# A change to a kernel

A Trainium2 kernel in raw Bass. Each change is traced through the code before it is run; then its result is given, and at the end why.

## The inputs

From the reference program:

~~~python
D_MODEL = 1024
BATCH = 1
SEQ = 512
DEPTH = 1
GDN_HEADS = 4
GDN_HEAD_DIM = 128
GDN_WIDTH = GDN_HEADS * GDN_HEAD_DIM
CONV_WIDTH = 4
GDN_CHUNK = 64
DSA_HEADS = 4
DSA_HEAD_DIM = 128
DSA_WIDTH = DSA_HEADS * DSA_HEAD_DIM
Q_RANK = 256
KV_RANK = 256
IDX_HEADS = 16
IDX_DIM = 64
IDX_TOPK_MAX = 256
Q_BLOCK = 128
REL_BUCKETS = 32
REL_MAX_DIST = 1024
PEER_HEADS = 8
PEER_KEYS = 128
PEER_EXPERTS = PEER_KEYS * PEER_KEYS
PEER_KEY_DIM = 256
PEER_TOPK = 16
PEER_BLOCK = 128
MIX_WIDTH = GDN_WIDTH + DSA_WIDTH
IN_SPLIT_SIZES = (GDN_WIDTH, GDN_WIDTH, GDN_WIDTH, GDN_WIDTH, GDN_HEADS, GDN_HEADS,
                  Q_RANK, KV_RANK, IDX_DIM, IDX_HEADS)
IN_WIDTH = sum(IN_SPLIT_SIZES)
EPS = 1e-6
F32 = jnp.float32
kernel_name = "hybrid_gdn_dsa_peer_block"
_drawn_inputs = setup_inputs
def setup_inputs(seed: int = 0) -> dict:
    key = jax.random.key(seed)
    ks = jax.random.split(key, 24)
    nrm = lambda k, shape, s: jax.random.normal(k, shape, F32) * s
    gain = lambda k, shape: 1.0 + 0.02 * jax.random.normal(k, shape, F32)
    dt = jnp.exp(jax.random.uniform(ks[4], (DEPTH, GDN_HEADS), F32, math.log(1e-3), math.log(1e-1)))
    return {
        "x": nrm(ks[0], (BATCH, SEQ, D_MODEL), 1.0),
        "ln1_g": gain(ks[1], (DEPTH, D_MODEL)),
        "w_in": nrm(ks[2], (DEPTH, D_MODEL, IN_WIDTH), D_MODEL ** -0.5),
        "conv_w": nrm(ks[3], (DEPTH, CONV_WIDTH, 3 * GDN_WIDTH), CONV_WIDTH ** -0.5),
        "a_log": jnp.log(jax.random.uniform(ks[5], (DEPTH, GDN_HEADS), F32, 1.0, 16.0)),
        "dt_bias": dt + jnp.log(-jnp.expm1(-dt)),
        "gdn_norm_g": gain(ks[6], (DEPTH, GDN_HEAD_DIM)),
        "q_norm_g": gain(ks[7], (DEPTH, Q_RANK)),
        "kv_norm_g": gain(ks[8], (DEPTH, KV_RANK)),
        "w_q_up": nrm(ks[9], (DEPTH, Q_RANK, DSA_WIDTH), Q_RANK ** -0.5),
        "w_qidx_up": nrm(ks[10], (DEPTH, Q_RANK, IDX_HEADS * IDX_DIM), Q_RANK ** -0.5),
        "w_kv_up": nrm(ks[11], (DEPTH, KV_RANK, 2 * DSA_WIDTH), KV_RANK ** -0.5),
        "idx_ln_g": gain(ks[12], (DEPTH, IDX_DIM)),
        "idx_ln_b": nrm(ks[13], (DEPTH, IDX_DIM), 0.02),
        "w_out": nrm(ks[14], (DEPTH, MIX_WIDTH, D_MODEL), MIX_WIDTH ** -0.5),
        "ln2_g": gain(ks[15], (DEPTH, D_MODEL)),
        "peer_w_query": nrm(ks[16], (DEPTH, D_MODEL, PEER_HEADS * PEER_KEY_DIM), D_MODEL ** -0.5),
        "peer_sub_keys_1": nrm(ks[17], (DEPTH, PEER_HEADS, PEER_KEYS, PEER_KEY_DIM // 2), (PEER_KEY_DIM // 2) ** -0.5),
        "peer_sub_keys_2": nrm(ks[18], (DEPTH, PEER_HEADS, PEER_KEYS, PEER_KEY_DIM // 2), (PEER_KEY_DIM // 2) ** -0.5),
        "peer_u": nrm(ks[19], (DEPTH, PEER_EXPERTS, D_MODEL), D_MODEL ** -0.5),
        "peer_v": nrm(ks[20], (DEPTH, PEER_EXPERTS, D_MODEL), PEER_HEADS ** -0.5),
        "rel_bias": nrm(ks[21], (REL_BUCKETS, DSA_HEADS), 0.5),
        "final_g": gain(ks[22], (D_MODEL,)),
    }
def setup_inputs(seed=0):
    import zlib
    import numpy as np
    out = dict(_drawn_inputs(seed))
    spreads = {}
    factors = {'gdn_norm_g': 21.178,
     'q_norm_g': 3.041,
     'kv_norm_g': 5.239,
     'idx_ln_g': 3.426,
     'idx_ln_b': 3.719,
     'final_g': 7.969,
     'ln2_g': 7.972}
    for name, (base, spread) in spreads.items():
        noise = np.random.default_rng([zlib.crc32(name.encode()), seed]).standard_normal(out[name].shape)
        drawn = base * np.exp(spread * noise) if base else spread * noise
        out[name] = __import__('jax').numpy.asarray(drawn.astype(out[name].dtype))
    for name, factor in factors.items():
        out[name] = (out[name] * factor).astype(out[name].dtype)
    return out
~~~

## The kernel

This version passes the check below. Parts that the changes do not touch are left out, as marked.

~~~python
from contextlib import ExitStack
import math
import numpy as np
import concourse.bass as bass
from concourse import mybir
F32 = mybir.dt.float32
F32R = mybir.dt.float32r
U32 = mybir.dt.uint32
BF16 = mybir.dt.bfloat16
F16 = mybir.dt.float16
GATE_SCALE = 2.0 ** 15
ACT = mybir.ActivationFunctionType
ALU = mybir.AluOpType
AX = mybir.AxisListType
P = 128
T = 512
NB = T // P
D = 1024
DC = D // P
H = 4
CONV = 4
CHUNK = 64
NCH = T // CHUNK
RANK = 256
IH, IDIM = 16, 64
TOPK = 128
BUCKETS = 32
# ... lines 28 to 33 left out
OWN = NB - 1
EARLY_DOTS = 104
DENSE = NB - 1
TD = DENSE * P
# ... lines 38 to 40 left out
NEG = -1e30
TAKEN = -3.0e38
OUT_OF_REACH = -2.0e38
C_ID, C_ONES, C_CUM, C_SAME, C_HALF0, C_ANTI, C_IOTA, C_CENTRE, C_CHUNKS = 0, 1, 2, 3, 4, 6, 7, 8, 9
# ... lines 45 to 51 stand in the diff
STARTS_OF = tuple(sum((b - a) * w for a, b, w in CAND_ROWS[:k]) for k in range(len(CAND_ROWS)))
CANDS = sum((b - a) * w for a, b, w in CAND_ROWS)
def constants():
    r, c = np.arange(P)[:, None], np.arange(P)[None, :]
    same = r // CHUNK == c // CHUNK
    t = np.zeros((P, C_N, P), np.float32)
    t[:, C_ID] = r == c
    t[:, C_ONES] = 1
    t[:, C_CUM] = same & (r <= c)
    t[:, C_SAME] = same
    t[:, C_HALF0] = (r < CHUNK) & (c >= 0)
    t[:, C_HALF0 + 1] = (r >= CHUNK) & (c >= 0)
# ... lines 64 to 66 left out
    chunk = t[:, C_CHUNKS:].reshape(P, -1, CHUNK)
    r, c = r % CHUNK, c[:, :CHUNK]
    chunk[:, K_ID] = r == c
    chunk[:, K_FAR] = FAR * (c >= r)
    chunk[:, K_NEAR] = -FAR * (c < r)
    chunk[:, K_CUM] = r <= c
    for level in range(LEVELS):
        w = 1 << level
        low = lambda r, c: (r // (2 * w) == c // (2 * w)) & (r // w % 2 == 1) & (c // w % 2 == 0)
        if level == 0:
            chunk[:, K_M0] = low(r, c)
        chunk[:, K_MT + level] = low(c, r)
    t[:, C_CHUNKS:] = chunk.reshape(P, -1, P)
    return t.reshape(P, C_N * P)
def bucket_rows():
    dist = T - 1 - np.arange(T + P)
    n = np.maximum(dist, 0)
    exact = BUCKETS // 2
    nf = np.maximum(n, 1).astype(np.float32)
    large = exact + (np.log(nf / np.float32(exact)) / np.float32(math.log(1024 / exact))
                     * np.float32(BUCKETS - exact)).astype(np.int32)
    b = np.where(n < exact, n, np.minimum(large, BUCKETS - 1))
# ... lines 89 to 94 left out
class Tables:
    def __init__(self, nc, outer):
        self.nc = nc
        self.held = []
        self.bank = [outer.enter_context(nc.psum_tensor(f"bank{i}", [P, T], F32)) for i in range(6)]
        self.pair = outer.enter_context(nc.psum_tensor("bank67", [P, 2 * T], F32))
        self.bank += [self.pair[:, k * T:(k + 1) * T] for k in range(2)]
        self.cst = outer.enter_context(nc.sbuf_tensor("cst", [P, C_N * P], F32))
        self.vec = outer.enter_context(nc.sbuf_tensor("vec", [P, V_N], F32))
# ... lines 104 to 110 left out
    def c(self, k, n=1):
        return self.cst[:, k * P:(k + n) * P]
    def chunk(self, k, n=1):
        return self.cst[:, C_CHUNKS * P + k * CHUNK:C_CHUNKS * P + (k + n) * CHUNK]
    def per_block(self, k):
        return self.chunk(k).unsqueeze(1).to_broadcast([P, NB, CHUNK])
def blocks(ap):
    return ap.rearrange("p (b c) -> p b c", b=NB)
def in_stage(t, a, x, proj, conv, hi, lo, x_hi, x_lo, sq, spare, parts):
# ... lines 120 to 138 left out
    bank = lambda i: t.bank[i % 4]
    with nc.Block() as block:
# ... lines 141 to 155 left out
        def _(act):
            f = nc.scalar.activation
            def split(i):
# ... lines 159 to 161 left out
                f(whi[:, i % 2, :], raw[:, i % 2, :], ACT.Copy).then_inc(w_high, 1)
            def store(i):
                act.wait_ge(summed, i + 1)
                f(dest(i), bank(i)[:], ACT.Copy).then_inc(stored, 1)
            def highs(cs):
                for c in cs:
                    act.wait_ge(normed, c + 1)
                    f(hi[:, c, :], slots[c], ACT.Copy).then_inc(high, 1)
# ... lines 170 to 187 left out
            for c in range(DC):
                if c % 2 == 0:
                    act.wait_ge(arrived[c // 2], 16)
                f(x_hi[:, c, :], x[:, c, :], ACT.Copy, scale=weight(c)).then_inc(rough_high, 1)
# ... lines 192 to 220 left out
        def _(dve):
            tt, stt = nc.vector.tensor_tensor, nc.vector.scalar_tensor_tensor
            def w_rest(i):
                dve.wait_ge(w_high, i + 1)
                tt(wlo[:, i % 2, :], raw[:, i % 2, :], whi[:, i % 2, :].bitcast(F32), ALU.subtract).then_inc(w_low, 1)
# ... lines 226 to 245 left out
            for c in range(DC):
                dve.wait_ge(rough_high, c + 1)
                stt(x_lo[:, c, :], x[:, c, :], weight(c), x_hi[:, c, :].bitcast(F32),
                    ALU.mult, ALU.subtract).then_inc(rough_low, 1)
# ... lines 250 to 278 left out
        def _(pool):
            for c in range(DC):
                pool.wait_ge(high, c + 1)
                nc.gpsimd.tensor_tensor(lo[:, c, :], slots[c], hi[:, c, :].bitcast(F32), ALU.subtract).then_inc(low, 1)
# ... lines 283 to 321 left out
class Tail:
    OUT, LEAD, N = DC, 4, DC + 2 * PH
    def __init__(self, t, x, mix, hi, lo, x_hi, x_lo, qy, raw, whi, wlo, inv, w_out, w_query, u, u_hi, u_lo, ahead):
        self.t, self.x, self.mix, self.hi, self.lo, self.x_hi, self.x_lo = t, x, mix, hi, lo, x_hi, x_lo
# ... lines 326 to 347 left out
    def split(self, act, i):
# ... lines 349 to 351 left out
        self.t.nc.scalar.activation(self.whi[:, i % 2, :], self.raw[:, i % 2, :], ACT.Copy).then_inc(self.w_high, 1)
    def delta_part(self, act, c):
        self.t.nc.scalar.activation(self.hi[:, c, :], self.mix[:, c, :], ACT.Copy).then_inc(self.delta_high, 1)
    def scalar(self, act):
        f, v = self.t.nc.scalar.activation, self.t.vec
        def highs(cs):
            for c in cs:
                act.wait_ge(self.normed, c + 1)
                f(self.hi[:, c, :], self.y[:, c, :], ACT.Copy).then_inc(self.high, 1)
        def store(q):
            act.wait_ge(self.summed, self.OUT + q + 1)
            f(self.qy[:, q, :], self.bank(self.OUT + q)[:], ACT.Copy).then_inc(self.q_stored, 1)
        for c in range(self.OUT):
            self.split(act, c + 2)
            act.wait_ge(self.out_stored, c + 1)
            f(self.x_hi[:, c, :], self.x[:, c, :], ACT.Copy, scale=self.gain(c)).then_inc(self.x_high, 1)
# ... lines 368 to 381 left out
        for e in range(2):
            act.wait_ge(self.u_in[e], 16)
            f(self.u_hi[:, e, :], self.u[:, e, :], ACT.Copy).then_inc(self.u_high, 1)
        for q in (2 * PH - 2, 2 * PH - 1):
            store(q)
    def vector(self, dve):
        tt, stt = self.t.nc.vector.tensor_tensor, self.t.nc.vector.scalar_tensor_tensor
        def w_rest(i):
            s = i % 2
            dve.wait_ge(self.w_high, i + 1)
            tt(self.wlo[:, s, :], self.raw[:, s, :], self.whi[:, s, :].bitcast(F32), ALU.subtract).then_inc(self.w_low, 1)
# ... lines 393 to 398 left out
        for c in range(self.OUT):
# ... lines 400 to 403 left out
            stt(self.x_lo[:, c, :], self.x[:, c, :], self.gain(c), self.x_hi[:, c, :].bitcast(F32),
                ALU.mult, ALU.subtract).then_inc(self.x_low, 1)
# ... lines 406 to 419 left out
        for e in range(2):
            dve.wait_ge(self.u_high, e + 1)
            tt(self.u_lo[:, e, :], self.u[:, e, :], self.u_hi[:, e, :].bitcast(F32), ALU.subtract).then_inc(self.u_low, 1)
    def first_rest(self, pool, i):
        pool.wait_ge(self.w_high, i + 1)
        self.t.nc.gpsimd.tensor_tensor(self.wlo[:, i, :], self.raw[:, i, :], self.whi[:, i, :].bitcast(F32),
                                       ALU.subtract).then_inc(self.w_low_first, 1)
    def delta_rest(self, pool, c):
        pool.wait_ge(self.delta_high, c + 1)
        self.t.nc.gpsimd.tensor_tensor(self.lo[:, c, :], self.mix[:, c, :], self.hi[:, c, :].bitcast(F32),
                                       ALU.subtract).then_inc(self.delta_low, 1)
    def unit_rest(self, pool, c, cols):
        self.t.nc.gpsimd.tensor_tensor(self.lo[:, c, cols], self.mix[:, c, cols], self.hi[:, c, cols].bitcast(F32),
                                       ALU.subtract).then_inc(self.unit_low, 1)
    def gpsimd(self, pool):
# ... lines 435 to 443 left out
        for c in range(DC):
            pool.wait_ge(self.high, c + 1)
            tt(self.lo[:, c, :], self.y[:, c, :], self.hi[:, c, :].bitcast(F32), ALU.subtract).then_inc(self.low, 1)
    def products(self, pe, i, cs):
        mm, s, bank = self.t.nc.tensor.matmul, i % 2, self.bank(i)
        if cs[0] == 0:
            pe.wait_ge(self.w_low_first, i + 1)
        for c in cs:
# ... lines 452 to 454 left out
            elif i == 0 and c == H:
                pe.wait_ge(self.unit_low, NB * H)
            mm(bank[:], self.whi[:, s, w], self.hi[:, c, :], start=c == 0, stop=False)
            mm(bank[:], self.whi[:, s, w], self.lo[:, c, :], start=False, stop=False)
# ... lines 459 to 461 left out
    def grouped(self, pe, i):
        mm, s, bank = self.t.nc.tensor.matmul, i % 2, self.bank(i)
        early = self.OUT <= i < self.OUT + self.LEAD
        high, low = (self.x_hi, self.x_lo) if early else (self.hi, self.lo)
# ... lines 466 to 493 left out
                pe.wait_ge(self.acc, DC - 1)
                self.t.nc.tensor.matmul(self.t.bank[6][:], self.t.c(C_ONES), self.y[:, 0, :],
                                        start=True, stop=True).then_inc(self.added, 1)
def mixer_stage(t, proj, conv, mix, hi, lo, qy, raw, front, tail, first_tiles, a_in):
# ... lines 498 to 504 stand in the diff
    s.update({n: t.sem("dsa_" + n) for n in (
        "wqi", "wq", "wkv", "rel", "w_idx", "up", "up_out", "strip", "strip_s", "strip_out",
        "bias", "summed_bias", "dots", "relu", "weighed", "score", "fenced", "masked", "logits", "peak", "exp", "prob",
        "prob_t", "turned", "pv", "mixed")})
# ... lines 509 to 521 left out
    units = [(b, h) for b in range(NB) for h in range(H)]
# ... lines 523 to 525 left out
    UNIT_BEST = {u: (3, 13 + u, 14 + u) for u in range(3)}
    with ExitStack() as ctx:
        def sb(name, shape):
            return ctx.enter_context(nc.sbuf_tensor("gdn_" + name, shape, F32))
        keyed, sq = qy[:, 0:2 * H], qy[:, 2 * H:4 * H]
# ... lines 531 to 536 stand in the diff
        up_q, mt_u = raw[:, 0:H], raw[:, H:2 * H]
        qeg, x_w = front[:, 0:H], front[:, H:2 * H]
        rel = sb("rel", [BUCKETS, H])
        w_idx = sb("w_idx", [P, NB, IH])
# ... lines 541 to 543 left out
        HALF = NB * CHUNK
        half0, half1 = slice(0, HALF), slice(HALF, 2 * HALF)
        halves = (slice(0, CHUNK), slice(CHUNK, P))
        square = [slice(b * CHUNK, (b + 1) * CHUNK) for b in range(NB)]
        kbg, kdec, vb = keyed[:, 0:H], keyed[:, H:2 * H], conv[:, 2 * H:3 * H]
# ... lines 549 to 555 stand in the diff
        keys_i = proj[:, KI0, PAD:PAD + T]
        sm = [small[:, i, :] for i in range(16)]
        xa, nx, z, u1, lnu, eq, rat, sp_, g, ebb, beta, gcol, eg_col, egam, beg, ea = sm
        g_neg = nx
# ... lines 560 to 583 left out
        def by_block(ap, width=P):
            return lambda h: ap.rearrange("p (b h) -> p b h", h=H)[:, :, h:h + 1].to_broadcast([P, NB, width])
        with nc.Block() as block:
            @block.sync
            def _(sp):
# ... lines 589 to 592 left out
                for h in range(H):
                    sp.dma_start(a_in["strip"][h:h + 1], strip[h:h + 1].unsqueeze(1).to_broadcast([1, COPIES, W])).then_inc(s["strip_out"], 16)
# ... lines 595 to 605 left out
                sp.wait_ge(s["up_out"], NUP)
                for i in range(tail.N):
                    tail.load(sp, i)
                sp.wait_ge(tail.summed, tail.OUT + tail.LEAD)
# ... lines 610 to 615 stand in the diff
                    pool.wait_ge(s["weighed"], q + 1)
                    if i > 1:
                        pool.wait_ge(s["score"], q)
                    first = relu_row(q - 1) if i == 1 else score[b]
                    nc.gpsimd.tensor_tensor(score[b][:, 0:S], first[:, 0:S], relu_row(q)[:, 0:S],
                                            ALU.add).then_inc(s["score"], 2 if i == 1 else 1)
                for b in range(1, NB):
# ... lines 623 to 628 left out
                def sum_bias(b):
                    S, o = (b + 1) * P, (NB - 1 - b) * P
# ... lines 631 to 638 left out
                for u, (b, h) in enumerate(units):
# ... lines 640 to 643 left out
                    tail.unit_rest(pool, H + h, slice(b * P, (b + 1) * P))
                    if u == 5:
                        tail.first_rest(pool, 0)
                    if 6 <= u < 10:
                        pool.wait_ge(s["peak"], u - 1)
                        tail.delta_rest(pool, u - 6)
                    if u == 10:
                        tail.first_rest(pool, 1)
                tail.gpsimd(pool)
            @block.vector
            def _(dve):
                chain = [0]
                def link(ins):
                    chain[0] += 1
                    ins.then_inc(s["chain"], 1)
                    dve.wait_ge(s["chain"], chain[0])
                tt_, ts = nc.vector.tensor_tensor, nc.vector.tensor_scalar
                stt = nc.vector.scalar_tensor_tensor
                def take_best(b, k0, k1):
                    sc = score[b][:, 0:(b + 1) * P]
                    for k in range(k0, k1):
# ... lines 665 to 668 left out
                        if k == ROUNDS - 1:
                            ts(sc, sc, TAKEN, NEG, ALU.not_equal, ALU.mult).then_inc(s["masked"], 1)
                dve.wait_ge(s["ab_t"], 1)
                link(nc.vector.tensor_copy(ab[:], blocks(t.bank[7][:])[:, :, IDIM:IDIM + 8]))
                r3 = lambda ap: ap.rearrange("p (b h) -> p b h", h=H)
                link(tt_(r3(xa), ab[:, :, 0:H], v[:, V_DTB:V_DTB + H].unsqueeze(1).to_broadcast([P, NB, H]), ALU.add))
                link(ts(nx, xa, -1.0, None, ALU.mult))
                tt_(nx, nx, xa, ALU.min).then_inc(s["ab"], 1)
                ts(w_idx[:], blocks(t.bank[7][:])[:, :, IDIM + 8:IDIM + 8 + IH], IH ** -0.5 * IDIM ** -0.5, None,
# ... lines 678 to 681 left out
                ts(u1, z, 1.0, None, ALU.add).then_inc(s["u1"], 1)
                dve.wait_ge(s["u1"], 1)
                link(ts(eq, u1, 1.0, None, ALU.is_equal))
                link(stt(rat, u1, -1.0, eq, ALU.add, ALU.add))
                link(nc.vector.reciprocal(rat, rat))
                link(tt_(rat, rat, z, ALU.mult))
                dve.wait_ge(s["log"], 1)
                link(tt_(lnu, lnu, eq, ALU.add))
                link(tt_(rat, rat, lnu, ALU.mult))
                link(stt(sp_, xa, 0.0, rat, ALU.max, ALU.add))
                tt_(r3(g_neg), r3(sp_), ea[:, 0:H].unsqueeze(1).to_broadcast([P, NB, H]), ALU.mult).then_inc(s["chain"], 1)
# ... lines 693 to 698 stand in the diff
                nc.vector.tensor_copy(strip[:, 0:T], t.bank[0][0:H, :]).then_inc(s["strip_s"], 1)
                nc.vector.memset(strip[:, T:W], NEG).then_inc(s["strip_s"], 1)
                dve.wait_ge(s["cums"], 1)
                nc.vector.tensor_copy(gcol, t.bank[6][:, 0:16]).then_inc(s["g_col"], 1)
                dve.wait_ge(s["g_col"], 1)
                link(tt_(egam, t.bank[6][:, 16:32], gcol, ALU.subtract))
                nc.vector.tensor_copy(ghalf[:], t.bank[6][:, 32:64].rearrange("p (a b) -> p a b", a=2)).then_inc(s["g_col"], 1)
# ... lines 706 to 713 stand in the diff
                    dve.wait_ge(s["at"], h + 1)
                    link(tt_(blocks(tt[:, h, :]), blocks(at[:, h, half0]), t.per_block(K_MT), ALU.mult))
                    tt_(blocks(tt[:, h, :]), t.per_block(K_ID), blocks(tt[:, h, :]), ALU.subtract).then_inc(s["prep"], 1)
                def norm_latents():
                    for i in range(4):
                        dve.wait_ge(s["linv"], i // 2 + 1)
                        stt(latent[i], latent[i], v[:, V_QN + i:V_QN + i + 1], log_inv[i // 2],
                            ALU.mult, ALU.mult).then_inc(s["latents"], 1)
                    dve.wait_ge(s["linv"], 3)
# ... lines 723 to 736 stand in the diff
                        norm_latents()
                    dve.wait_ge(s["exp3"], 3 * (h + 1))
                    tt_(qeg[:, h, :], qk[:, h, :], eg, ALU.mult)
                    link(tt_(blocks(dn), blocks(dn), by_block(beta, CHUNK)(h), ALU.mult))
                    dve.wait_ge(s["kk"], h + 1)
                    tt_(am[h % 2], t.bank[3][:, half1], dn, ALU.mult).then_inc(s["a"], 1)
                    tt_(attn[:, h, half0], t.bank[3][:, half0], dt, ALU.mult).then_inc(s["qk"], 1)
# ... lines 744 to 746 left out
                def level_mask(level, h):
                    if level > 1:
                        dve.wait_ge(s["x"], H * (level - 2) + h + 1)
                    tt_(blocks(mt[:, h, :]), blocks(at[:, h, half0]), t.per_block(K_MT + level),
# ... lines 751 to 753 left out
                for level in range(1, LEVELS):
# ... lines 755 to 757 left out
                    for h in range(H):
                        dve.wait_ge(s["tx"], H * (level - 1) + h + 1)
                        both = slice(0, T) if level < LEVELS - 1 else half1
                        tt_(pair[:, h, both], pair[:, h, both], t.bank[4 + h][:, both], ALU.subtract).then_inc(s["level"], 1)
# ... lines 762 to 766 left out
                states, vn, dec = (tmp[:, 0, :], tmp[:, 3, :]), tmp[:, 1, :], tmp[:, 2, :]
# ... lines 768 to 770 left out
                u4 = mt_u.rearrange("p h (b c) -> p h b c", b=NB)
                for n in range(NCH):
                    b, rows = n // 2, slice(CHUNK * (n % 2), CHUNK * (n % 2) + CHUNK)
                    state, after = states[n % 2], states[(n + 1) % 2]
                    dve.wait_ge(s["ws"], n + 1)
                    tt_(vn[rows, :].rearrange("p (h c) -> p h c", h=H), u4[rows, :, b, :],
                        t.bank[4][rows, :].rearrange("p (h c) -> p h c", h=H), ALU.subtract).then_inc(s["vnew"], 1)
                    decay = ghalf[:, n % 2, b * H:(b + 1) * H].unsqueeze(2).to_broadcast([P, H, P])
                    if n < NCH - 1:
                        link(tt_(dec.rearrange("p (h c) -> p h c", h=H), state.rearrange("p (h c) -> p h c", h=H),
                                 decay, ALU.mult))
                    for part in range(2):
                        if part and n < NCH - 1:
                            dve.wait_ge(s["ds"], n + 1)
                            tt_(after, dec, t.bank[6][:], ALU.add).then_inc(s["state"], 1)
                            dve.wait_ge(s["state"], n + 1)
                        take_best(*CHUNK_BEST[n][part])
                def logits(u):
                    b, h = units[u]
                    S, o = (b + 1) * P, (NB - 1 - b) * P
# ... lines 791 to 801 left out
                def probabilities(u):
# ... lines 803 to 806 left out
                    ts(pr[:, u % 4, 0:S], pr[:, u % 4, 0:S], r, None, ALU.mult).then_inc(s["prob"], 1)
                def delta_out(h):
                    dve.wait_ge(s["oinv"], h + 1)
                    link(stt(qeg[:, h, :], qk[:, h, :], v[:, V_GDN:V_GDN + 1], oinv[:, h, :], ALU.mult, ALU.mult))
                    tt_(mix[:, h, :], qeg[:, h, :], proj[:, Z0 + h, PAD:PAD + T], ALU.mult).then_inc(s["delta_mixed"], 1)
# ... lines 812 to 821 left out
                tail.vector(dve)
            @block.scalar
            def _(act):
                a = nc.scalar.activation
                def take_up(n):
# ... lines 827 to 829 left out
                    else:
# ... lines 831 to 833 left out
                        dest, bank = (up_q, up_k)[m % 2][:, m // 2, :] if m < 2 * H else vt[:, m - 2 * H, :], up_bank(n - NIDX)
                    a(dest, bank[:], ACT.Copy).then_inc(s["up_out"], 1)
# ... lines 836 to 844 left out
                def weigh(q):
# ... lines 846 to 850 left out
                    a(relu_row(q)[:, 0:S], relu_row(q)[:, 0:S], ACT.Copy, scale=w_idx[:, b, i:i + 1]).then_inc(s["weighed"], 1)
                def weighted(first, end):
                    for q in range(first, end, 2):
                        rectify(q)
                        rectify(q + 1)
# ... lines 856 to 861 stand in the diff
                a(z, nx, ACT.Exp).then_inc(s["exps"], 1)
                a(ebb.rearrange("p (b h) -> p b h", h=H), ab[:, :, H:2 * H], ACT.Exp, scale=-1.0).then_inc(s["exps"], 1)
                act.wait_ge(s["centred"], 1)
                a(csq, keys_i, ACT.Square).then_inc(s["csq"], 1)
                act.wait_ge(s["u1"], 1)
                a(lnu, u1, ACT.Ln).then_inc(s["log"], 1)
                for k, width in enumerate((RANK, RANK, IDIM)):
                    act.wait_ge(s["lsum"], k + 1)
                    a(log_inv[k], t.bank[3 + k][:], ACT.Ln, scale=1.0 / width,
                      bias=v[:, V_EPS:V_EPS + 1]).then_inc(s["llog"], 1)
                act.wait_ge(s["g_col"], 2)
                a(eg_col, gcol, ACT.Exp).then_inc(s["decays"], 1)
                a(egam, egam, ACT.Exp).then_inc(s["decays"], 1)
                a(ghalf[:], ghalf[:], ACT.Exp).then_inc(s["decays"], 1)
                for k in range(3):
                    act.wait_ge(s["llog"], k + 1)
                    a(log_inv[k], log_inv[k], ACT.Exp, scale=-0.5).then_inc(s["linv"], 1)
                def turn(h):
                    act.wait_ge(s["a_t"], h + 1)
                    a(at[:, h, half0], t.bank[5][:, half0], ACT.Copy).then_inc(s["at"], 1)
                for h in range(H):
                    act.wait_ge(s["grow"], h + 1)
                    if h:
                        act.wait_ge(s["qk"], h)
                    a(eg, t.bank[0][:], ACT.Exp).then_inc(s["exp3"], 1)
                    a(dn, t.bank[4][:, half0], ACT.Exp, scale=-1.0).then_inc(s["exp3"], 1)
                    a(dt, t.bank[4][:, half1], ACT.Exp).then_inc(s["exp3"], 1)
# ... lines 889 to 895 left out
                for level in range(1, LEVELS):
                    for h in range(H):
                        act.wait_ge(s["x"], H * (level - 1) + h + 1)
                        a(xs[:, h, :], t.bank[h % 2][:, half0], ACT.Copy).then_inc(s["xs"], 1)
# ... lines 900 to 903 left out
                for h in range(H):
                    act.wait_ge(s["w_t"], h + 1)
                    for c, rows in enumerate(halves):
                        ins = a(blocks(x_w[:, h, :])[:, :, rows], blocks(t.bank[(4 + h, 2 + h % 2)[c]][:, half0]), ACT.Copy)
                    ins.then_inc(s["w"], 1)
                weighted(EARLY, EARLY + 4)
                for n in range(NCH):
# ... lines 911 to 919 left out
                    out_n = t.bank[5][:, 0:H * CHUNK].rearrange("p (h c) -> p h c", h=H)
                    a(osq[:, :, n * CHUNK:(n + 1) * CHUNK], out_n, ACT.Square).then_inc(s["osq"], 1)
                    a(qk[:, 0:H, n * CHUNK:(n + 1) * CHUNK], out_n, ACT.Copy).then_inc(s["o_copy"], 1)
# ... lines 923 to 937 left out
                def store(u):
# ... lines 939 to 941 left out
                    a(tail.hi[:, H + h, at_], t.bank[6 + u % 2][:, 0:P], ACT.Copy)
                    a(mix[:, H + h, at_], t.bank[6 + u % 2][:, 0:P], ACT.Copy).then_inc(s["mixed"], 1)
# ... lines 944 to 947 left out
                for u, (b, h) in enumerate(units):
# ... lines 949 to 952 left out
                    a(prt[:, u % 4, 0:S], t.bank[4 + u % 2][:, 0:S], ACT.Copy).then_inc(s["turned"], 1)
# ... lines 954 to 959 left out
                    if u in (4, 8):
                        if u == 4:
                            act.wait_ge(s["score"], 3 * IH)
                        tail.split(act, (u - 4) // 4)
                    if 5 <= u < 5 + H:
                        act.wait_ge(s["delta_mixed"], u - 4)
                        tail.delta_part(act, u - 5)
                store(len(units) - 1)
                tail.scalar(act)
            @block.tensor
            def _(pe):
                mm, tr = nc.tensor.matmul, nc.tensor.transpose
                ident, ones = t.c(C_ID), t.c(C_ONES)
                for b in range(NB):
                    last = tr(t.bank[7][:, b * P:(b + 1) * P], proj[:, KI0, PAD + b * P:PAD + (b + 1) * P], ident)
# ... lines 975 to 981 left out
                mm(t.bank[5][:], t.c(C_SAME), csq, start=True, stop=True).then_inc(s["lsum"], 1)
# ... lines 983 to 985 left out
                mm(t.bank[6][:, 0:16], t.c(C_CUM), g, start=True, stop=True)
                mm(t.bank[6][:, 16:32], t.c(C_SAME), g, start=True, stop=True)
                mm(t.bank[6][:, 32:48], t.c(C_HALF0), g, start=True, stop=True)
                mm(t.bank[6][:, 48:64], t.c(C_HALF0 + 1), g, start=True, stop=True).then_inc(s["cums"], 1)
                def row_sums(h):
# ... lines 991 to 1003 stand in the diff
                    if h:
                        pe.wait_ge(s["taken"], h)
                    for src, bank in ((k, 1), (conv[:, 2 * H + h, :], 2)):
                        for b in range(NB):
                            last = tr(t.bank[bank][:, b * P:(b + 1) * P], src[:, b * P:(b + 1) * P], ident)
                        last.then_inc(s["tiles_t"], 1)
                    if h:
                        pe.wait_ge(s["qk"], h)
                    for b in range(NB):
                        for c, rows in enumerate(halves):
                            w = slice(b * P + c * CHUNK, b * P + (c + 1) * CHUNK)
                            both = t.bank[3][rows, :].rearrange("p (k n) -> p k n", k=2)[:, :, square[b]]
                            last = mm(both, k[:, w], qk[:, h:2 * H:H, w], start=True, stop=True)
                    last.then_inc(s["kk"], 1)
                def up_project(n):
                    k = n - NIDX
                    m = UPS[k] if k >= 0 else -1
                    if m < 0:
                        if n == 0:
                            pe.wait_ge(s["wqi"], 16)
                            pe.wait_ge(s["latents"], 2)
                            pe.wait_ge(s["decays"], 3)
# ... lines 1026 to 1054 left out
                def index_dots(q):
                    b, i = of_block(q)
                    S = (b + 1) * P
                    if q == 0:
                        pe.wait_ge(s["up_out"], NIDX)
                        pe.wait_ge(s["kin"], 2)
                        pe.wait_ge(s["kk"], H)
# ... lines 1062 to 1066 left out
                        if q >= 2:
                            pe.wait_ge(s["relu"], q - 1)
                        bank = t.bank[2 + q % 2]
                    rows = slice(IDIM * (i % 2), IDIM * (i % 2) + IDIM)
                    mm(bank[:, 0:S], up_idx[i // 2][rows, b * P:(b + 1) * P], keys_i[rows, 0:S],
                       start=True, stop=True).then_inc(s["dots"], 1)
                pe.wait_ge(s["strip_s"], 2)
                row_sums(0)
                pe.wait_ge(s["llog"], 3)
                products(0)
                for h in range(H):
                    if h + 1 < H:
                        row_sums(h + 1)
                        products(h + 1)
                    if h == 0:
                        up_project(0)
# ... lines 1083 to 1086 left out
                    for b in range(NB):
                        for rows in halves:
                            last = mm(t.bank[5][rows, square[b]], am[h % 2][rows, square[b]], t.chunk(K_ID)[rows, :],
# ... lines 1090 to 1095 left out
                for level in range(1, LEVELS):
# ... lines 1097 to 1109 left out
                    for h in range(H):
                        pe.wait_ge(s["xs"], done + h + 1)
                        new_ti, new_tt = t.bank[4 + h][:, half0], t.bank[4 + h][:, half1]
# ... lines 1113 to 1127 left out
                for h in range(H):
# ... lines 1129 to 1135 left out
                    for b in range(NB):
# ... lines 1137 to 1140 left out
                    for b in range(NB):
# ... lines 1142 to 1146 left out
                states, vn = (tmp[:, 0, :], tmp[:, 3, :]), tmp[:, 1, :]
# ... lines 1148 to 1152 left out
                for n in range(NCH):
                    b, rows = n // 2, slice(CHUNK * (n % 2), CHUNK * (n % 2) + CHUNK)
                    cols = slice(n * CHUNK, (n + 1) * CHUNK)
# ... lines 1156 to 1227 left out
def value_layer(t, raw, v_d, gates_d, active_d, w_own, ahead, v_hi, v_lo, w, w_hi, w_lo, own, kept, x, last_d, out_d, small):
# ... lines 1229 to 1243 left out
    HALF = D // 2
# ... lines 1245 to 1284 left out
    def split(act, e, j, par):
        nc.scalar.activation(v_hi[:, par, :], raw[:, j, :], ACT.Copy).then_inc(v_high, 1)
    def follow(act, e, par):
        act.wait_ge(gated, e + 1)
        nc.scalar.activation(w_hi[:, par, :], w[:, par, :], ACT.Copy).then_inc(w_high, 1)
# ... lines 1290 to 1333 left out
    def vector(dve, first_weights):
        def minus(out, a, high, done):
            nc.vector.tensor_tensor(out, a, high.bitcast(F32), ALU.subtract).then_inc(done, 1)
# ... lines 1337 to 1395 left out
        mm = nc.tensor.matmul
# ... lines 1397 to 1435 left out
def route_stage(t, x, qy, y, hi, lo, raw, front, back, u_hi, u_lo, u_d, gates_d, active_d, v_d, eidx, w_own, ahead, last_d, out_d):
    nc = t.nc
    N = PK
    BODY, BODIES = 16, (4, DENSE, 1)
# ... lines 1440 to 1455 left out
    with ExitStack() as ctx:
        def sb(name, shape, dt=F32):
            return ctx.enter_context(nc.sbuf_tensor("rt_" + name, shape, dt))
# ... lines 1459 to 1515 left out
        with nc.Block() as block:
# ... lines 1517 to 1552 left out
            def _(act):
# ... lines 1554 to 1559 left out
                def send(i, j):
                    chunk, half = (j - 3) // 4, (j - 3) % 4
                    if half == 0:
                        act.wait_ge(s["moved"], 2 * (BODY * i + j + 1))
                    if half < 2:
                        rows = slice(half * PK // 2, (half + 1) * PK // 2)
                        act.dma_start(gates_d[:, bass.ds(4 * i + chunk, 1), rows, :],
                                      table[chunk % 2][:, rows, :]).then_inc(sent[chunk % 2], 16)
                def move(i, j, head):
                    at, chunk = BODY * i + j, j // 4
                    if j % 4 == 0 and not (head and chunk < 2):
                        act.wait_ge(sent[chunk % 2], 16 * 2 * (2 * i + chunk // 2))
                    for g in range(2):
                        act.wait_ge(s["placed"], 2 * at + g + 1)
                        col = j % 4 * TOK + 4 * g
                        a(table[chunk % 2][:, :, col:col + 4],
                          t.bank[2 + 2 * (j % 2) + g][:].rearrange("p (n e) -> p e n", n=4),
                          ACT.Copy, scale=1.0 / GATE_SCALE).then_inc(s["moved"], 1)
# ... lines 1578 to 1580 left out
                def keep_slots(i, bank):
                    act.wait_ge(s["slots_t"], i)
                    cols = tokens(i)
# ... lines 1584 to 1587 left out
                    a(gate[:, cols], chosen, ACT.Copy, scale=GATE_SCALE).then_inc(s["slots"], 1)
                def step(phase, i, j, head):
                    e = number(phase, i, j)
                    if phase == 0 and j == 0 and i:
                        act.wait_ge(s["scores"], PH * i)
                        a(qb, qy[:, :, tokens(i)], ACT.Copy).then_inc(s["picked"], 1)
                    fresh = head and phase == 0 and j < 2
                    if not fresh:
                        act.wait_ge(ld_u[j % 4], 16 * (turn(phase, i, j) + 1))
                        act.wait_ge(first, e - 1)
                        a(u_hi[:, j % 2, :], raw[:, j % 4, :], ACT.Copy).then_inc(u_high, 1)
# ... lines 1599 to 1634 left out
                a(ahead["h_tok"], h_tok[:], ACT.Copy).then_inc(s["kept"], 1)
# ... lines 1636 to 1639 left out
            def _(pool):
                def low(e):
                    pool.wait_ge(u_high, e + 1)
                    nc.gpsimd.tensor_tensor(u_lo[:, e % 2, :], raw[:, e % 4, :], u_hi[:, e % 2, :].bitcast(F32),
                                            ALU.subtract).then_inc(u_low, 1)
# ... lines 1645 to 1659 left out
            def _(dve):
                d = nc.vector
                links = [0]
                def link(ins):
                    links[0] += 1
                    ins.then_inc(s["chain"], 1)
                    dve.wait_ge(s["chain"], links[0])
                def low(e, j):
                    dve.wait_ge(u_high, e + 1)
                    d.tensor_tensor(u_lo[:, j % 2, :], raw[:, j % 4, :], u_hi[:, j % 2, :].bitcast(F32),
                                    ALU.subtract).then_inc(u_low_late, 1)
# ... lines 1671 to 1699 left out
                def best_pairs(i):
# ... lines 1701 to 1715 left out
                    d.tensor_tensor(soft[:], top[:], top[:, :, 0:1].to_broadcast([P, PH, PTOP]),
                                    ALU.subtract).then_inc(s["tops"], 1)
# ... lines 1718 to 1760 left out
                def finish(i):
# ... lines 1762 to 1765 left out
                    d.tensor_tensor(gates_out.rearrange("p (h k) -> p h k", h=PH), soft[:],
                                    total[:].unsqueeze(2).to_broadcast([P, PH, PTOP]), ALU.mult).then_inc(s["chosen"], 1)
                def split_gates(i):
                    dve.wait_ge(s["slots"], i)
                    cols = tokens(i)
# ... lines 1771 to 1832 left out
            def _(pe):
# ... lines 1834 to 1840 left out
                def step(phase, i, j, head):
# ... lines 1842 to 1865 left out
                    chunk = [slice(c * P, (c + 1) * P) for c in range(DC)]
# ... lines 1867 to 1876 left out
                    if phase == 1 and head and j == 3:
                        pe.wait_ge(s["moved"], 3)
                        turn_slots(NB - 1, t.bank[4])
                        pe.wait_ge(s["slots"], NB - 1)
                    if phase == 1:
                        at = BODY * i + j
                        if head and j == 0:
                            pe.wait_ge(s["slots"], NB - 2)
# ... lines 1885 to 1928 left out
def build(nc, a):
    with ExitStack() as outer:
        t = Tables(nc, outer)
        def aligned(ctx, name, unit):
            short = -nc.sbuf_base % unit
            if short:
                ctx.enter_context(nc.sbuf_tensor(name, [P, short // 4], F32))
# ... lines 1936 to 1941 left out
        (hi_rows, hi), (lo_rows, lo), (raw_rows, rough_hi), (front_rows, rough_lo) = (
            twins(outer, k, DC) for k in ("hi", "lo", "raw", "front"))
# ... lines 1944 to 1954 left out
        with ExitStack() as inner:
            place = nc.sbuf_base
            proj = inner.enter_context(nc.sbuf_tensor("proj", [P, NPROJ + 1, PAD + T + 1], F32))
# ... lines 1958 to 1964 left out
            tail = Tail(t, x, y, hi, lo, rough_hi, rough_lo, qy, weights, *w_parts, proj[:, 8, 0:T], a["w_out"], a["w_query"],
# ... lines 1966 to 1969 left out
        with ExitStack() as peer:
            peer.enter_context(nc.sbuf_tensor("u_parts_place", [P, 4, D], F32))
# ... lines 1972 to 1976 left out
            spread = 8 * TD
# ... lines 1978 to 1983 left out
def layout(inputs):
# ... lines 1985 to 1989 left out
    cols = [w_in[:, 0:ab], w_in[:, rest:idx], w_in[:, idx:idx + IDIM],
# ... lines 1991 to 2037 left out
~~~

## The check

Each version is built for the chip and then run in the instruction-level simulator with its race detector on. The run must end, and the outputs must be finite and agree with the reference within bounds. A version can fail by a data race, a semaphore race, a deadlock, NaN or inf, wrong values, a read of memory that it has not written, or a refusal by the build. The simulator fills memory that was never written with NaN and refuses most reads of bytes that still belong to an earlier tile. The race detector takes semaphore waits and drains, with what follows from them, as order. Queue order serves between TensorE's matmuls and transposes, except in the row-tile case below; on another engine it does not order a compute instruction's write after an earlier compute instruction's read, whatever the distance. It also counts as data races, when nothing orders them, two engines on one PSUM bank and 32-partition quadrant, reads included; two matmuls from different row tiles of one tiling mode into one bank and quadrant; and two Pool instructions in which different Q7 cores both read or both write the same 16 partitions, the cores being counted from each operand's start partition. A wait on an engine's compute instruction covers its earlier compute instructions. Most reads of SBUF or PSUM bytes last written under another tensor's name are refused, padding included.

## Change 1, to the kernel above

~~~diff
--- before.py
+++ after.py
@@ -45,7 +45,7 @@
 LEVELS = 6
 K_ID, K_FAR, K_NEAR, K_CUM, K_M0, K_MT = 0, 1, 2, 3, 4, 5
 C_N = C_CHUNKS + (K_MT + LEVELS + 1) // 2
-FAR = 1e30
+FAR = 2.0 ** 100
 V_LN1, V_LN2, V_CONV, V_GDN, V_QN, V_KVN, V_IG, V_IB, V_EPS, V_ALOG, V_DTB, V_QK, V_ROWS, V_N = (
     0, 8, 24, 72, 73, 75, 77, 78, 79, 80, 84, 88, 96, 96 + 2 * 16)
 CAND_ROWS = ((0, 1, 16), (1, 2, 8), (2, 4, 5), (4, 8, 3), (8, 16, 1))
@@ -498,7 +498,7 @@
     nc = t.nc
     s = {n: t.sem("gdn_" + n) for n in (
         "chain", "ab_t", "ab", "exps", "u1", "log",
-        "g", "beta", "cums", "g_col", "decays", "beg", "gl", "grow", "exp3", "tiles_t", "kk",
+        "g", "g_split", "exact", "beta", "cums", "g_col", "decays", "beg", "gl", "grow", "exp3", "tiles_t", "kk",
         "taken", "qk", "a", "a_t", "at", "prep", "mt", "x", "xs", "tx", "level", "u_t", "w_t", "u", "w", "zero",
         "ws", "vnew", "out", "o_copy", "ds", "state", "osq", "ossq", "olog", "oinv", "delta_mixed",
         "lsq", "mean", "centred", "csq", "lsum", "llog", "linv", "latents", "kin")}
@@ -531,6 +531,11 @@
         ab = sb("ab", [P, NB, 8])
         small = sb("small", [P, 16, 16])
         ghalf = sb("ghalf", [P, 2, 16])
+        g_parts = ctx.enter_context(nc.sbuf_tensor("gdn_g_parts", [P, 4, 16], F32R))
+        g_hi, g_lo, neg_hi, neg_lo = [g_parts[:, k, :] for k in range(4)]
+        x_sums, x_masks = tail.lo[:, H + 1, :], tail.lo[:, H + 2, 0:2 * P]
+        x_cum, x_same, x_half = x_sums[:, 0:P], x_sums[:, P:2 * P], (x_sums[:, 2 * P:3 * P], x_sums[:, 3 * P:])
+        x_ident, x_far, x_near = x_masks[:, 0:P], x_masks[:, P:P + CHUNK], x_masks[:, P + CHUNK:]
         wqi = hi[:, 0:H].rearrange("p (c k) t -> p c (k t)", c=2)
         at = hi[:, H:2 * H]
         attn, tmp = lo[:, 0:H], lo[:, H:2 * H]
@@ -549,7 +554,7 @@
         pair = sq[:, 0:H]
         ti, tt = pair[:, :, half0], pair[:, :, half1]
         mt, xs = mt_u[:, :, half0], x_w[:, :, half0]
-        gl, eg = tmp[:, 0, half0], up_q[:, 0, :]
+        gl_hi, gl_lo, eg = tail.lo[:, H, half0], tail.lo[:, H, half1], up_q[:, 0, :]
         dn, dt = up_q[:, 1, half0], up_q[:, 1, half1]
         am = (up_q[:, 3, half0], up_q[:, 3, half1])
         latent = [proj[:, CQ0 + i, PAD:PAD + T] for i in range(4)]
@@ -610,6 +615,13 @@
                 first_tiles(sp)
             @block.gpsimd
             def _(pool):
+                pool.wait_ge(s["g_split"], 1)
+                for h in range(H):
+                    if h:
+                        pool.wait_ge(s["grow"], h)
+                    nc.gpsimd.tensor_tensor(blocks(gl_hi), t.per_block(K_CUM), by_block(g_hi.bitcast(F32), CHUNK)(h), ALU.mult)
+                    nc.gpsimd.tensor_tensor(blocks(gl_lo), t.per_block(K_CUM), by_block(g_lo.bitcast(F32), CHUNK)(h),
+                                            ALU.mult).then_inc(s["gl"], 1)
                 def accumulate(q):
                     b, i = of_block(q)
                     S = (b + 1) * P
@@ -693,6 +705,10 @@
                 chain[0] += 1
                 dve.wait_ge(s["chain"], chain[0])
                 ts(g, g_neg, -1.0, None, ALU.mult).then_inc(s["g"], 1)
+                link(nc.vector.tensor_copy(neg_hi, g_neg))
+                link(tt_(neg_lo, g_neg, neg_hi.bitcast(F32), ALU.subtract))
+                ts(g_hi, neg_hi.bitcast(F32), -1.0, None, ALU.mult)
+                ts(g_lo, neg_lo.bitcast(F32), -1.0, None, ALU.mult).then_inc(s["g_split"], 1)
                 link(ts(beta, ebb, 1.0, None, ALU.add))
                 nc.vector.reciprocal(beta, beta).then_inc(s["beta"], 1)
                 dve.wait_ge(s["strip"], 1)
@@ -706,8 +722,6 @@
                 dve.wait_ge(s["decays"], 3)
                 tt_(beg, beta, eg_col, ALU.mult).then_inc(s["beg"], 1)
                 dve.wait_ge(s["beg"], 1)
-                def spread(h):
-                    tt_(blocks(gl), t.per_block(K_CUM), by_block(g, CHUNK)(h), ALU.mult).then_inc(s["gl"], 1)
                 def first_level(h):
                     link(tt_(blocks(ti[:, h, :]), blocks(am[h % 2]), t.per_block(K_M0), ALU.mult))
                     link(tt_(blocks(ti[:, h, :]), t.per_block(K_ID), blocks(ti[:, h, :]), ALU.subtract))
@@ -723,14 +737,11 @@
                     stt(keys_i, keys_i, v[:, V_IG:V_IG + 1], log_inv[2], ALU.mult, ALU.mult).then_inc(s["kin"], 1)
                     dve.wait_ge(s["kin"], 1)
                     ts(keys_i, keys_i, v[:, V_IB:V_IB + 1], None, ALU.add).then_inc(s["kin"], 1)
-                spread(0)
                 for h in range(H):
                     dve.wait_ge(s["tiles_t"], 2 * (h + 1))
                     tt_(blocks(kbg[:, h, :]), blocks(t.bank[1][:]), by_block(beg)(h), ALU.mult)
                     tt_(blocks(kdec[:, h, :]), blocks(t.bank[1][:]), by_block(egam)(h), ALU.mult)
                     tt_(blocks(vb[:, h, :]), blocks(t.bank[2][:]), by_block(beta)(h), ALU.mult).then_inc(s["taken"], 1)
-                    if h + 1 < H:
-                        spread(h + 1)
                     if h:
                         first_level(h - 1)
                     else:
@@ -856,6 +867,9 @@
                         weigh(q)
                         weigh(q + 1)
                 a(ea[:, 0:H], v[:, V_ALOG:V_ALOG + H], ACT.Exp).then_inc(s["exps"], 1)
+                a(x_sums, t.c(C_CUM, 4), ACT.Copy).then_inc(s["exact"], 1)
+                a(x_ident, t.c(C_ID), ACT.Copy).then_inc(s["exact"], 1)
+                a(x_masks[:, P:], t.chunk(K_FAR, 2), ACT.Copy).then_inc(s["exact"], 1)
                 for i in range(4):
                     a(lsq[i], latent[i], ACT.Square).then_inc(s["lsq"], 1)
                 act.wait_ge(s["ab"], 1)
@@ -991,13 +1005,20 @@
                     pe.wait_ge(s["gl"], h + 1)
                     if h:
                         pe.wait_ge(s["exp3"], 3 * h)
+                    if h == 0:
+                        pe.wait_ge(s["exact"], 3)
                     for c, cols in enumerate(halves):
-                        mm(blocks(t.bank[0][:])[:, :, cols], t.c(C_HALF0 + c), blocks(gl), start=True, stop=True)
-                    for side, far in ((half0, K_FAR), (half1, K_NEAR)):
+                        half = blocks(t.bank[0][:])[:, :, cols]
+                        mm(half, x_half[c], blocks(gl_hi), start=True, stop=False)
+                        mm(half, x_half[c], blocks(gl_lo), start=False, stop=True)
+                    for side, far in ((half0, x_far), (half1, x_near)):
                         side = blocks(t.bank[4][:, side])
-                        mm(side, t.c(C_SAME), blocks(gl), start=True, stop=False)
-                        mm(side, t.c(C_CUM), by_block(g_neg, CHUNK)(h), start=False, stop=False)
-                        last = mm(side, ident, t.per_block(far), start=False, stop=True)
+                        mm(side, x_same, blocks(gl_hi), start=True, stop=False)
+                        mm(side, x_same, blocks(gl_lo), start=False, stop=False)
+                        mm(side, x_cum, by_block(neg_hi, CHUNK)(h), start=False, stop=False)
+                        mm(side, x_cum, by_block(neg_lo, CHUNK)(h), start=False, stop=False)
+                        last = mm(side, x_ident, far.unsqueeze(1).to_broadcast([P, NB, CHUNK]),
+                                  start=False, stop=True)
                     last.then_inc(s["grow"], 1)
                 def products(h):
                     k = qk[:, H + h, :]
~~~

### Trace

1. The diff, hunk by hunk.
 - `FAR`: 1e30 becomes 2^100, in the cst mask chunks.
 - Semaphores `g_split` and `exact` are added.
 - Buffers: `g_parts` is a new F32R [P,4,16] tensor, 256 bytes per partition. `x_sums` is tail.lo row H+1. `x_masks` is tail.lo row H+2, columns 0:256.
 - `gl` (tmp row 0, half0) is replaced by `gl_hi` and `gl_lo`, the two halves of tail.lo row H.
 - Pool: four rounds of two products open its program and increment `gl`.
 - DVE: four instructions make `neg_hi`, `neg_lo`, `g_hi`, `g_lo`, ending in `g_split`.
 - DVE: `spread` is removed, with its calls before and inside the head loop.
 - ACT: three copies increment `exact`.
 - PE: `row_sums` uses the F32R operands and more matmuls in banks 0 and 4.

2. FAR and the masks. `K_FAR` holds 2^100 where c >= r, and `K_NEAR` holds -2^100 where c < r. ACT takes `ACT.Exp, scale=-1.0` of the first side and plain Exp of the second, so both give 0. A power of two also survives rounding to a shorter mantissa. This closes.

3. Slices. `t.c(C_CUM, 4)` covers indices 2, 3, 4, 5: CUM, SAME, HALF0, HALF0+1, 512 columns in all. `x_cum` takes 0:128, `x_same` 128:256, and the `x_half` pair 256:384 and 384:512. `t.chunk(K_FAR, 2)` is 128 columns into `x_masks[:, P:]`, so `x_far` is 128:192 and `x_near` 192:256. All match.

4. DVE split. `g_neg` is produced with a chain increment, and `dve.wait_ge(s["chain"], chain[0])` follows. `link` waits after `neg_hi` and again after `neg_lo`, so `g_hi` and `g_lo` read finished values. The `g_split` increment sits on `g_lo` and covers the earlier `g_hi`. Signs: g = -g_neg, and g_hi + g_lo = -(neg_hi + neg_lo). The arithmetic is sound.

5. Pool rounds. For h=0 Pool waits `g_split` >= 1, writes both halves, and `gl` becomes 1. For h=1 it waits `grow` >= 1, which is on the last matmul of row_sums(0), so the overwrite is safe. For h=3 it waits `grow` >= 3 and `gl` becomes 4. PE waits `gl` >= h+1. Both Pool instructions start at partition 0 in all operands, so each Q7 core stays on its own 16 partitions. The operands are in SBUF, which GpSimd may access.

6. Can Pool's new opening block something that PE needs before row_sums(3)? The `accumulate` work waits on `weighed`, which needs `index_dots`, and that waits `pe.wait_ge(s["kk"], H)`, reached only after products(3). The printed lines show no cycle.

7. Names. `gl_hi`, `gl_lo`, `x_sums` and `x_masks` are written and read under tail.lo. `tmp` is row H onward of the mixer's `lo`; its printed uses (`states`, `vn`, `dec`) come after the levels, whose `tx` waits follow every `row_sums`. Where `lsq`, `csq` and `log_inv` lie is in left-out lines, so whether they meet rows H to H+2 cannot be settled here.

8. Matmul groups. In bank 0, the c=0 columns get start=True then stop=True before the c=1 group starts. The second start clears written bits and not data, as the Trainium skill's PSUM page states, and the first group is already complete. In bank 4, side half0 finishes five matmuls before half1 starts. Nothing partial is lost. The Trainium skill does not say whether an F32R moving operand may have a zero innermost step.

9. Which waits went away with `spread(0)`? Formerly it stood after
 `dve.wait_ge(s["decays"], 3)`
 and `dve.wait_ge(s["beg"], 1)`. ACT's three `decays` increments follow its loop
 `a(log_inv[k], t.bank[3 + k][:], ACT.Ln, ...).then_inc(s["llog"], 1)`.
 So PE's wait on `gl` >= 1 used to imply that ACT had finished reading banks 3, 4 and 5. Does anything else now give PE that?

10. PE's order is printed:
 `pe.wait_ge(s["strip_s"], 2)`
 `row_sums(0)`
 `pe.wait_ge(s["llog"], 3)`
 `products(0)`.
 The `llog` wait stands after row_sums(0), which writes banks 0 and 4. Its waits for h=0 are `gl` >= 1 and `exact` >= 3.
 - `exact` is reached by ACT before its `lsq` work, well before the Ln loop.
 - `gl` = 1 now needs Pool, which needs `g_split`, which needs DVE past `log`. The `log` increment is on `a(lnu, u1, ACT.Ln)`, immediately before the Ln loop.
 - `strip_s` = 2 needs DVE past `beta` and `strip`. The printed lines there wait on nothing from the loop.
 None of them reaches `llog` = 2, the increment on the read of bank 4 (k=1).

11. Could the `cums` path supply it? DVE's `g_col` copies lead to ACT's `decays`, but PE does not wait on `decays` before row_sums(0); that wait is in up_project(0). The left-out lines 983-985 lie between the `lsum` matmul and the `cums` matmuls. They must at least hold the wait for `g`, and the write of bank 0 that the strip copy reads has to stand somewhere before. No printed line orders the bank 4 read.

12. Bank 0 for comparison: DVE's strip copy reads `t.bank[0][0:H, :]` and increments `strip_s`, which PE awaits. That bank closes. Later heads close too, since h>0 waits `exp3` >= 3h, covering ACT's reads of banks 0 and 4.

13. The pair on bank 4: ACT reads `t.bank[4][:]`, all quadrants, for `log_inv[1]`. PE writes `blocks(t.bank[4][:, side])` with 128 output partitions. The PSUM page of the Trainium skill calls two engines on one bank and quadrant a collision; here there is also an unordered overwrite of data that ACT still has to read. The race detector needs order and finds none.

14. Ranking. The unordered PE write of bank 4 against ACT's Ln read follows from the waits rather than from timing. Legality of the zero-step F32R operand and the placement of `lsq` stay unproved. The forecast is a data race in row_sums(0), caused by moving the `gl` producer ahead of the `decays` wait.

Verdict before the run: it fails with a data race (chance of passing: 10 in 100).

### Result

The version failed with a data race.

~~~text
PsumBankConflict: PSUM bank conflict (core 0): PE WRITE(bank4) and the earlier Activation READ(bank4) both use PSUM bank 4, partitions 0-31, and nothing orders them: the earlier instruction is Activation instruction #110 and engine PE is only synchronized with Activation instructions through #108.
Prior Instruction I-2308 : ACT Activation wait:S[gdn_lsum]>=2 out=[dt.float32@proj_set+4644:[[11352, 128], [1, 512]]] in=[dt.float32@bank4_set:[[512, 128], [1, 512]], dt.float32@vec_set+79:[[128, 128], [1, 1]], 0.00390625, 0] func=ActivationFunctionType.Ln  update:S[gdn_llog]++1
Current Instruction I-3025 :  PE Matmult out=[dt.float32@bank4_set:[[512, 128], [1, 256]]] in=[dt.float32r@lo_parts_50_set+2048:[[4096, 128], [1, 256]], dt.float32r@lo_parts_50_set+2688:[[4096, 128], [1, 128]]] start_tensor_calc=True stop_tensor_calc=False tile_size=(128, 128) tile_position=(0, 0) 
~~~

## Trying a fix

Steps 9, 10 and 13 found this fault: Activation instruction #110 is the `Ln` read of bank 4 that raises `gdn_llog` after `gdn_lsum` >= 2; PE's matmul I-3025 opens the first side of bank 4 in `row_sums(0)`, synchronized only through #108. The existing `llog` wait must precede that call.

~~~diff
--- before.py
+++ after.py
@@ -1093,6 +1093,6 @@
                        start=True, stop=True).then_inc(s["dots"], 1)
                 pe.wait_ge(s["strip_s"], 2)
+                pe.wait_ge(s["llog"], 3)
                 row_sums(0)
-                pe.wait_ge(s["llog"], 3)
                 products(0)
                 for h in range(H):
~~~

With the wait first, all three `Ln` reads of banks 3 to 5 precede every matmul of `row_sums(0)`, and `products(0)` still follows it. No cycle appears: the `lsum` matmuls stand earlier in PE's program and the `Ln` loop needs neither `gl` nor `grow`. No space or count changes. The remaining risk is a fault hidden behind the first, such as an unprinted buffer under `x_masks` or numerical values, so passing is likely but not certain. Chance of passing: 77 in 100.

The patched version passed the check.

The run confirms that the moved wait closes the bank 4 race and that no further fault shows in the simulator; the patched version was not run on a chip. It cures the fault and keeps the whole change. The cause's "must precede that call" is too strong: a wait for `llog` >= 2 inside `row_sums`, before the bank 4 matmuls, would order the pair too. The patch gives up the overlap of the bank 0 matmuls with the `Ln` reads.

## Why change 1 failed

The deciding rule is the check's: two engines on one PSUM bank and 32-partition quadrant need order. The PSUM page of the Trainium skill makes it real on trn2: an overlap raises `PSUM_COLLISION` and spoils reads, and an early PE write would also replace the sums. The chip does not guard against this; whether timing lets the two meet was not run. Before the change, `spread(0)` stood behind DVE's `decays` wait and protected the read.

The trace in hindsight. Steps 9 and 10 decided it and hold: the removed `spread(0)` carried the `decays` order, and the new path stops at `log`. Step 13 holds too and names the pair.

Step 11 touched left-out lines but rested on the printed absence of a `decays` wait before `row_sums(0)`. Step 7 left the placement of `lsq`, `csq` and `log_inv` open, and step 8 the zero-step F32R operand. The patched version keeps both and passes, so neither is a fault under this check; for the chip itself that remains not run.

To carry over. When the producer of an awaited buffer moves to another engine or to an earlier place in its own program, list the waits that stood before the old producer. For each order among them that the consumer relied on, check that some wait still gives it, as for a PSUM bank that the consumer overwrites and another engine was reading.
